# A change to a kernel

A Trainium2 kernel in Tile for eight cores. Each change is traced through the code before it is run; then its result is given, and at the end why.

## The inputs

From the reference program:

~~~python
D_MODEL = 1024
BATCH = 1
SEQ = 512
DEPTH = 1
SSM_HEADS = 16
SSM_HEAD_DIM = 64
SSM_D_INNER = SSM_HEADS * SSM_HEAD_DIM
SSM_GROUPS = 2
SSM_STATE = 128
SSM_CONV_DIM = SSM_D_INNER + 2 * SSM_GROUPS * SSM_STATE
GDN_HEADS = 8
GDN_HEAD_K = 128
GDN_HEAD_V = 128
GDN_K_DIM = GDN_HEADS * GDN_HEAD_K
GDN_V_DIM = GDN_HEADS * GDN_HEAD_V
GDN_QKV_DIM = 2 * GDN_K_DIM + GDN_V_DIM
CONV_K = 4
CHUNK = 64
FFN_HIDDEN = -(-8 * D_MODEL // (3 * 256)) * 256
EPS = 1e-6
IN_SPLIT_SIZES = (SSM_D_INNER, SSM_CONV_DIM, SSM_HEADS,
                  GDN_QKV_DIM, GDN_V_DIM, GDN_HEADS, GDN_HEADS,
                  D_MODEL, D_MODEL)
IN_DIM = sum(IN_SPLIT_SIZES)
IN_SPLIT_IDX = tuple(int(i) for i in np.cumsum(IN_SPLIT_SIZES)[:-1])
kernel_name = "hybrid_ssd_gdn_gated_merge_block"
_first_inputs = setup_float32
_narrow_inputs = setup_float32
~~~

## The kernel

This version passes the check below. Parts that the changes do not touch are left out, as marked.

~~~python
from concourse import mybir, bass
from concourse.alu_op_type import AluOpType as A
from concourse.replica_groups import PhysicalAddress, get_dma_mask_from_physical, logical_to_physical_core_id
F = mybir.ActivationFunctionType
BF = mybir.dt.bfloat16
F32 = mybir.dt.float32
SYNC = mybir.DependencyInfo(mybir.DependencyClass.Sync, mybir.DependencyReason.DATA)
NOSYNC = mybir.DependencyInfo(mybir.DependencyClass.NoSync, mybir.DependencyReason.SCHED_ONLY)
C_ZS, C_XS, C_B, C_C, C_DT = 0, 1024, 2048, 2304, 2560
C_Q, C_K, C_V = 2576, 3600, 4624
C_ZG, C_A, C_BETA = 5648, 6672, 6680
C_GS, C_GG = 6688, 7712
EPS = 1e-6
def input_shard_spec():
    ax = ("core_a", "core_b", "hbm")
    return {
        "ssm_dt_bias": (None, ax),
        "ssm_a_log": (None, ax),
        "ssm_d": (None, ax),
        "gdn_a_log": (None, ax),
        "gdn_dt_bias": (None, ax),
    }
def kernel(tc, ins, outs):
    nc = tc.nc
    V, S, PE, G = nc.vector, nc.scalar, nc.tensor, nc.gpsimd
    pid = nc.partition_id()
    grp = pid // 4
    out = outs[0]
    def nosync(after, before):
        tc.add_manual_dep(after.ins, before.ins.name, NOSYNC, reason="act table phase")
    with tc.sbuf_pool(name="sb", bufs=1) as sb, tc.psum_pool(name="ps", bufs=1) as ps:
        _n = [0]
        def T(shape, dt=BF, name=None, tag=None, bufs=1):
            _n[0] += 1
            if tag:
                return sb.tile(shape, dt, name=name or f"t{_n[0]}", tag=tag, bufs=bufs)
            return sb.tile(shape, dt, name=name or f"t{_n[0]}")
        def TB(shape, dt=BF, name=None):
            return T(shape, dt, name, tag="two_k", bufs=24)
        def TT(shape=(128, 512), dt=BF):
            return T(list(shape), dt, tag="tmp", bufs=5)
        def P(tag, shape, dt=F32, bufs=2):
            _n[0] += 1
            return ps.tile(shape, dt, name=f"p{_n[0]}", tag=tag, bufs=bufs)
# ... lines 45 to 50 left out
        HS = [128, 128, 96]
        actR = [T([HS[t], 8, 64], name=f"actR{t}") for t in range(3)]
        bcx = nc.dram_tensor("bcx", [8, 64, 512], BF, kind="Internal").ap()
        shared = [bcx] + [t[:] for t in (gsR, ggR, ysR, ygR, x2t, rall, *actR)]
        with tc.collective(replica_groups=[list(range(8))], shared_outs=shared, sems=15) as cc:
            def a2a(dst, src, sem):
                inc = cc.remote_dma_broadcast_einops(dst[:], src[:], remote_sem=cc.sems[sem], rearrange="R p S f -> S p R f")
                cc.wait_inc(cc.sems[sem], inc, acquire=[dst[:]])
            def ag(dst, src, sem, pat):
                inc = cc.remote_dma_broadcast_einops(dst[:], src[:], remote_sem=cc.sems[sem], repeat=pat)
                cc.wait_inc(cc.sems[sem], inc, acquire=[dst[:]])
            ident = T([128, 128], name="ident")
            ones = T([128, 128], name="ones")
            V.memset(ones[:], 1.0)
            G.affine_select(out=ident[:], in_=ones[:], pattern=[[1, 128]], compare_op=A.is_equal, fill=0.0,
                            base=0, channel_multiplier=-1)
            epsc = T([128, 2], F32, name="epsc")
            V.memset(epsc[:, 0:1], EPS)
            V.memset(epsc[:, 1:2], 128.0 * EPS * EPS)
            half = T([128, 4], F32, name="half")
            V.memset(half[:], 0.5)
            xt = [TB([128, 1024], name=f"x{c}") for c in range(4)]
            for c in range(4):
                nc.sync.dma_start(out=xt[c][:], in_=ins["x"][0, 128 * c:128 * (c + 1), :])
            nrow = T([8, 128], name="nrow")
            G.dma_start(out=nrow[:], in_=ins["norm_mix_w"][0].rearrange("(k p) -> k p", p=128))
            grow = T([4, 3, 128], name="grow")
            G.dma_start(out=grow[:], in_=ins["gdn_conv_w"][0].rearrange("t (b c) -> t b c", b=3)[:, :, bass.ds(pid * 128, 128)])
            scw, scb = ins["ssm_conv_w"][0], ins["ssm_conv_b"]
            brow = T([5, 128], name="brow")
            for h in range(2):
                G.dma_start(out=brow[0:4, h * 64:(h + 1) * 64], in_=scw[:, bass.ds(pid * 64 + 1024, 64)])
                G.dma_start(out=brow[4:5, h * 64:(h + 1) * 64], in_=scb[:, bass.ds(pid * 64 + 1024, 64)])
            win = ins["w_in"][0].rearrange("(k p) c -> p k c", p=128)
            w = {}
            def wload(nm, off):
                w[nm] = TB([128, 8, 128], name="w_" + nm)
                nc.sync.dma_start(out=w[nm][:], in_=win[:, :, bass.ds(off, 128)])
            wload("k", pid * 128 + C_K)
            wab = T([128, 8, 4], name="wab")
            nc.sync.dma_start(out=wab[:, :, 0:2], in_=win[:, :, bass.ds(pid * 2 + C_DT, 2)])
            nc.sync.dma_start(out=wab[:, :, 2:3], in_=win[:, :, bass.ds(pid + C_A, 1)])
            nc.sync.dma_start(out=wab[:, :, 3:4], in_=win[:, :, bass.ds(pid + C_BETA, 1)])
            bias4 = T([128, 3], name="bias4")
            alog = T([128, 3], name="alog")
            dcol = T([128, 1], name="dcol")
            nc.sync.dma_start(out=bias4[:, 0:2], in_=ins["ssm_dt_bias"][0:1, :].to_broadcast([128, 2]))
            nc.sync.dma_start(out=bias4[:, 2:3], in_=ins["gdn_dt_bias"][0:1, :].to_broadcast([128, 1]))
            nc.sync.dma_start(out=alog[:, 0:2], in_=ins["ssm_a_log"][0:1, :].to_broadcast([128, 2]))
            nc.sync.dma_start(out=alog[:, 2:3], in_=ins["gdn_a_log"][0:1, :].to_broadcast([128, 1]))
            w["bc"] = TB([128, 8, 64], name="w_bc")
            nc.sync.dma_start(out=w["bc"][:], in_=win[:, :, bass.ds(pid * 64 + C_B, 64)])
            wload("q", pid * 128 + C_Q)
            wload("v", pid * 128 + C_V)
            srow = T([5, 128], name="srow")
            G.dma_start(out=srow[0:4, :], in_=scw[:, bass.ds(pid * 128, 128)])
            G.dma_start(out=srow[4:5, :], in_=scb[:, bass.ds(pid * 128, 128)])
            wload("xs", pid * 128 + C_XS)
            wload("zs", pid * 128 + C_ZS)
            wload("zg", pid * 128 + C_ZG)
            lrow = T([17, 128], name="lrow")
            nc.sync.dma_start(out=lrow[0:8], in_=ins["norm_ffn_w"][0].rearrange("(k p) -> k p", p=128))
            nc.sync.dma_start(out=lrow[8:16], in_=ins["ssm_norm_w"][0].rearrange("(k p) -> k p", p=128))
            nc.sync.dma_start(out=lrow[16:17], in_=ins["gdn_norm_w"][:, :])
            wload("gs", pid * 128 + C_GS)
            nc.sync.dma_start(out=dcol[0:64, :], in_=ins["ssm_d"][:, 0:1].to_broadcast([64, 1]))
            nc.sync.dma_start(out=dcol[64:128, :], in_=ins["ssm_d"][:, 1:2].to_broadcast([64, 1]))
            wload("gg", pid * 128 + C_GG)
            xo = TB([128, 1024], name="xo")
            nc.sync.dma_start(out=xo[0:64], in_=ins["x"][0, bass.ds(pid * 64, 64), :])
            fwb = T([128, 256], name="fwb")
            for c in range(4):
                nc.sync.dma_start(out=fwb[c * 32:(c + 1) * 32, :],
                                  in_=ins["final_norm_w"][c * 256:(c + 1) * 256].unsqueeze(0).to_broadcast([32, 256]))
            bulk = []
            def bload(deep=4, **kw):
                d = nc.sync.dma_start(**kw)
                if len(bulk) >= deep:
                    tc.add_manual_dep(d.ins, bulk[-deep].ins.name, SYNC, reason="bound the queue ahead of the exchanges")
                bulk.append(d)
                return d
            wps, wpg, wo = (T([128, 8, 1024], name=n) for n in ("wps", "wpg", "wo"))
            for t, key in ((wps, "w_proj_ssm"), (wpg, "w_proj_gdn"), (wo, "w_out")):
                src = ins[key][0].rearrange("(k p) c -> p k c", p=128)
                for k in range(8):
                    bload(out=t[:, k], in_=src[:, k])
            wf = T([128, 8, 2, 352], name="wf")
            fsrc = ins["w_ffn_in"][0].rearrange("(k p) c -> p k c", p=128)
            for k in range(0, 8, 4):
                wfl2 = bload(out=wf[:, k:k + 4, 0, :], in_=fsrc[:, k:k + 4, bass.ds(pid * 352, 352)])
                wfl = bload(out=wf[:, k:k + 4, 1, :], in_=fsrc[:, k:k + 4, bass.ds(pid * 352 + 2816, 352)])
            tri = T([128, 128], name="tri")
            G.affine_select(out=tri[:], in_=ones[:], pattern=[[1, 128]], compare_op=A.is_ge, fill=0.0,
                            base=0, channel_multiplier=-1)
            neg = T([128, 128], name="neg")
            V.memset(neg[:], 0.0)
            G.affine_select(out=neg[:], in_=neg[:], pattern=[[1, 128]], compare_op=A.is_ge, fill=-1e30,
                            base=0, channel_multiplier=-1)
            lmask = []
            for l in range(7):
                b = 1 << l
                m = T([128, 128], name=f"lm{l}")
                mv = m[:].rearrange("p (n h r) -> p n h r", h=2, r=b)
                V.memset(m[:], 0.0)
                V.memset(mv[:, :, 1, :], -1.0)
                nb = 128 // (2 * b)
                G.affine_select(out=m[:], in_=m[:], pattern=[[-2 * b, nb], [0, 2 * b]], compare_op=A.is_ge, fill=0.0,
                                base=0, channel_multiplier=1)
                G.affine_select(out=m[:], in_=m[:], pattern=[[2 * b, nb], [0, 2 * b]], compare_op=A.is_ge, fill=0.0,
                                base=b - 1, channel_multiplier=-1)
                lmask.append(m)
            Pb, M = [None], [None]
            for l in range(1, 7):
                MP = TB([128, 2, 4, 128], name=f"MP{l}")
                G.memset(MP[:, 1], 0.0)
                Pb.append(MP[:, 1])
                M.append(MP[:, 0])
            ub = [T([128, 515], name=f"u{i}") for i in range(2)]
            ubc = T([128, 259], name="ubc")
            V.memset(ubc[0:64, 0:3], 0.0)
            for t in ub:
                V.memset(t[:, 0:3], 0.0)
            S.preload_act_table_set("natural_log_exp_and_others")
            def nv(i):
                return i.rearrange("p a b -> p (a b)")
            ss = T([128, 5], F32, name="ss")
            lnr, rst = T([128, 4], F32), T([128, 4], F32)
            junkA, junkV = TB([128, 1024]), TB([128, 1024])
            cols = T([128, 64], F32, name="cols")
            hT = T([128, 8, 512], name="hT")
            CW = {"q": 8, "k": 12, "v": 16, "bc": 20, "xs": 26}
            diag, hlast = {}, []
            def mkdiag(nm, eng):
                diag[nm] = T([128, 4, 128], name="dg_" + nm)
                for j in range(4):
                    cw = cols[:, CW[nm] + j:CW[nm] + j + 1]
                    if eng is V:
                        di = V.tensor_scalar(diag[nm][:, j, :], in0=ident[:], scalar1=cw, scalar2=None, op0=A.mult)
                        if hlast:
                            nosync(di, hlast[0])
                    else:
                        G.tensor_scalar(diag[nm][:, j, :], in0=ident[:], scalar1=cw, scalar2=1.0, op0=A.mult, op1=A.mult)
            def sqA(src, o):
                S.activation(junkA[:, 0:src.shape[1]], src, F.Square, accum_out=o)
            def sqV(src, o):
                V.scalar_tensor_tensor(junkV[:, 0:src.shape[1]], in0=src, scalar=1.0, in1=src, op0=A.mult, op1=A.mult, accum_out=o)
            def proj1(pm, nm, k):
                PE.matmul(pm[:], lhsT=w[nm][:, k, :], rhs=hT[:, k, :], start=(k == 0), stop=(k == 7))
            ENG = mybir.EngineType
            with tc.manual_schedule(engines={ENG.PE, ENG.DVE, ENG.Activation}):
                pwm = P("mm", [128, 512])
                def warm(n):
                    for _ in range(n):
                        PE.matmul(pwm[:], lhsT=xt[0][:, 0:128], rhs=xt[0][:, 0:512], start=True, stop=True)
                pts_ = [P("cA" if i < 2 else "cB", [128, 2, 4, 128], BF) for i in range(4)]
                pc = P("ms", [128, 64], BF)
                for c in range(4):
                    warm((2, 2, 1, 0)[c])
                    for k in range(8):
                        PE.transpose(pts_[k // 2][:, k % 2, c, :], xt[c][:, k * 128:(k + 1) * 128], ident[:])
                    if c == 2:
                        PE.transpose(pc[:, 0:8], nrow[:], ident[0:8, 0:8])
                warm(1)
                for b in range(3):
                    PE.transpose(pc[:, 8 + 4 * b:12 + 4 * b], grow[:, b, :], ident[0:4, 0:4])
                sqA(xt[0][:], ss[:, 0:1])
                sqA(xt[1][:], ss[:, 1:2])
                sqA(xt[3][:, 0:512], ss[:, 3:4])
                sqV(xt[2][:], ss[:, 2:3])
                V.tensor_copy(cols[:, 0:8], pc[:, 0:8])
                sqV(xt[3][:, 512:1024], ss[:, 4:5])
                V.tensor_tensor(ss[:, 3:4], ss[:, 3:4], ss[:, 4:5], op=A.add)
                pab = P("ms", [128, 4, 4])
                pmk = P("mm", [128, 512])
                def abproj(k):
                    for c in range(4):
                        PE.matmul(pab[:, c, :], lhsT=hT[:, k, c * 128:(c + 1) * 128], rhs=wab[:, k, :],
                                  start=(k == 0 and c == 0), stop=(k == 7), skip_group_check=True)
                rbf = T([128, 4], name="rbf")
                Rr = T([128, 512], name="Rr")
                for k in range(8):
                    src = nv(pts_[k // 2][:, k % 2])
                    if k % 2:
                        S.activation(hT[:, k, :], src, F.Copy, scale=cols[:, k:k + 1])
                    else:
                        hv = V.tensor_scalar(hT[:, k, :], in0=src, scalar1=cols[:, k:k + 1], scalar2=None, op0=A.mult)
                    if k == 1:
                        S.activation(lnr[:], ss[:, 0:4], F.Ln, scale=1.0 / 1024, bias=epsc[:, 0:1])
                        S.activation(rst[:], lnr[:], F.Exp, scale=-0.5)
                        V.tensor_copy(rbf[:], rst[:])
                    proj1(pmk, "k", k)
                    if k == 3:
                        pR = P("cA", [128, 4, 128])
                        for c in range(4):
                            PE.matmul(pR[:, c, :], lhsT=rbf[:, c:c + 1].to_broadcast([128, 128]), rhs=ident[:], start=True, stop=True)
                    if k >= 4:
                        abproj(k - 4)
                S.copy(Rr[:], nv(pR[:]))
                for k in range(4, 8):
                    abproj(k)
                PE.transpose(pc[:, 20:25], brow[:], ident[0:5, 0:5])
                V.tensor_copy(cols[:, 8:25], pc[:, 8:25])
                mkdiag("k", V)
                hlast.append(hv)
                ea = T([128, 3], F32)
                S.activation(ea[:], alog[:], F.Exp)
            man = tc.manual_schedule(engines={ENG.PE})
            man.__enter__()
            fillq = []
            def fill(n=1):
                for _ in range(n):
                    if fillq:
                        fillq.pop(0)()
            st = {}
            def f_proj(nm, post):
                def f(k):
                    if k == 0:
                        st[nm] = P("mm", [128, 512])
                    proj1(st[nm], nm, k)
                    if k == 7 and post is not None:
                        post(st[nm])
                return [lambda k=k: f(k) for k in range(8)]
            def f_conv(i, nm, post):
                def f(j):
                    if j == 0:
                        st["c" + nm] = P("ms" if nm == "k" else "mm", [128, 512])
                    PE.matmul(st["c" + nm][:], lhsT=diag[nm][:, j, :], rhs=ub[i][:, j:j + 512], start=(j == 0), stop=(j == 3))
                    if j == 3:
                        post(st["c" + nm])
                return [lambda j=j: f(j) for j in range(4)]
            def ucopy(i, pm, eng):
                return V.tensor_tensor(ub[i][:, 3:515], pm[:], Rr[:], op=A.mult)
            u4 = T([128, 4, 4], F32)
            V.tensor_tensor(u4[:], pab[:], rst[:].unsqueeze(2).to_broadcast([128, 4, 4]), op=A.mult)
            V.tensor_tensor(u4[:, :, 0:3], u4[:, :, 0:3], bias4[:].unsqueeze(1).to_broadcast([128, 4, 3]), op=A.add)
            u4i = V.tensor_scalar(u4[:, :, 3], in0=u4[:, :, 3], scalar1=-1.0, scalar2=None, op0=A.mult)
            nosync(ucopy(0, pmk, V), u4i)
            mkdiag("bc", V)
            mkdiag("q", G)
            bch = T([128, 1], F32)
            nosync(V.tensor_scalar(bch[:], in0=cols[:, 24:25], scalar1=0.5, scalar2=None, op0=A.mult), hv)
            pbc = P("mm", [128, 256])
            def bcproj(k):
                for hf in range(2):
                    PE.matmul(pbc[hf * 64:(hf + 1) * 64], lhsT=w["bc"][:, k, :], rhs=hT[:, k, hf * 256:(hf + 1) * 256],
                              start=(k == 0), stop=(k == 7), skip_group_check=True)
            for k in range(6):
                bcproj(k)
            ab3, en3, l3, sp3 = (T([128, 4, 4], F32) for _ in range(4))
            S.activation(ab3[:], u4[:], F.Abs)
            S.activation(en3[:], ab3[:], F.Exp, scale=-1.0)
            last_ln = S.activation(l3[:], en3[:], F.Ln, bias=1.0)
            pxt = S.preload_act_table_set("exp_and_others")
            nosync(pxt, last_ln)
            explist = []
            def xact(*a, **kw):
                i = S.activation(*a, **kw)
                nosync(i, pxt)
                explist.append(i)
                return i
            V.scalar_tensor_tensor(sp3[:], in0=u4[:], scalar=0.0, in1=l3[:], op0=A.max, op1=A.add)
            gv = T([128, 3, 4], F32, name="gv")
            V.scalar_tensor_tensor(gv[:], in0=sp3[:, :, 0:3].rearrange("p c h -> p h c"), scalar=-1.0,
                                   in1=ea[:].unsqueeze(2).to_broadcast([128, 3, 4]), op0=A.mult, op1=A.mult)
            ghi, glo = T([128, 3, 4]), T([128, 3, 4])
            V.tensor_copy(ghi[:], gv[:])
            V.tensor_tensor(glo[:], gv[:], ghi[:], op=A.subtract)
            beta = T([128, 4], F32)
            xact(beta[:], sp3[:, :, 3], F.Exp, scale=-1.0)
            late = []
            qf = f_proj("q", lambda pm: late.append(ucopy(1, pm, V)))
            KQ = T([128, 2, 512], name="KQ")
            def tsilu(dst, pcv):
                th = T([128, 512], F32, tag="f2k", bufs=2)
                xact(th[:], pcv[:], F.Tanh, scale=0.5)
                return V.scalar_tensor_tensor(dst, in0=th[:], scalar=1.0, in1=pcv[:], op0=A.add, op1=A.mult)
            for f in f_conv(0, "k", lambda pcv: tsilu(KQ[:, 0, :], pcv)):
                f()
            for k in (6, 7):
                bcproj(k)
            for hf in range(2):
                V.tensor_tensor(ubc[hf * 64:(hf + 1) * 64, 3:259], pbc[hf * 64:(hf + 1) * 64], Rr[hf * 64:(hf + 1) * 64, hf * 256:(hf + 1) * 256], op=A.mult)
            V.tensor_tensor(ubc[64:128, 0:3], pbc[0:64, 253:256], Rr[0:64, 253:256], op=A.mult)
            pg = P("cB", [128, 2, 12])
            for i, m in enumerate((tri, ones)):
                PE.matmul(pg[:, i, :], lhsT=m[:], rhs=nv(ghi[:]), start=True, stop=False)
                PE.matmul(pg[:, i, :], lhsT=m[:], rhs=nv(glo[:]), start=False, stop=True)
            EG, E = [None] * 2, [None] * 3
            def rows(h, tag):
                pr = P(tag, [128, 4, 128])
                for c in range(4):
                    PE.matmul(pr[:, c, :], lhsT=ghi[:, h, c:c + 1].to_broadcast([128, 128]), rhs=tri[:], start=(c == 0), stop=False,
                              skip_group_check=True)
                    PE.matmul(pr[:, c, :], lhsT=glo[:, h, c:c + 1].to_broadcast([128, 128]), rhs=tri[:], start=False, stop=True,
                              skip_group_check=True)
                return pr
            def decay(h, pr):
                PE.matmul(pr[:], lhsT=ident[:], rhs=neg[:].unsqueeze(1).to_broadcast([128, 4, 128]), start=False, stop=True,
                          skip_group_check=True)
                E[h] = T([128, 4, 128], name=f"E{h}")
                for c in range(4):
                    xact(E[h][:, c, :], pr[:, c, :], F.Exp, bias=ngc[:, h * 4 + c:h * 4 + c + 1])
            cc3 = T([128, 3, 12], F32, name="cc3")
            ngc = T([128, 12], F32)
# ... lines 355 to 357 left out
            V.tensor_tensor(cc3[:, 1, :], cc3[:, 2, :], cc3[:, 0, :], op=A.subtract)
            pr2 = rows(2, "cA")
            decay(2, pr2)
            silus = []
            pls = [None]
            mp1 = []
            def silu(o, i, **kw):
                if pls[0] is None:
                    pls[0] = S.preload_act_table_set("silu_and_others")
                    for a in explist + mp1:
                        nosync(pls[0], a)
                a = S.activation(o, i, F.Silu, **kw)
                nosync(a, pls[0])
                silus.append(a)
                return a
            vT, BT, CT, xsT = (T([128, 512], name=n) for n in ("vT", "BT", "CT", "xsT"))
            zg, zs = T([128, 512], name="zg"), T([128, 512], name="zs")
            pcb = P("ms", [128, 256])
            for j in range(4):
                PE.matmul(pcb[:], lhsT=diag["bc"][:, j, :], rhs=ubc[:, j:j + 256], start=(j == 0), stop=(j == 3))
            xth = T([128, 512], F32, tag="f2k", bufs=2)
            xh, th_ = xth[:, 0:256], xth[:, 256:512]
            xact(xh[:], pcb[:], F.Identity, scale=0.5, bias=bch[:, 0:1])
            xact(th_[:], xh[:], F.Tanh)
            bcs = T([64, 512], name="bcs")
# ... lines 383 to 388 left out
            for c in range(4):
                PE.matmul(pss[:, c:c + 1], lhsT=sqk[:, c * 128:(c + 1) * 128], rhs=ones[:, 0:1], start=True, stop=True)
            pk = P("cB", [128, 4, 128])
            for c in range(4):
# ... lines 393 to 396 left out
            ex3 = T([128, 3, 12], F32, name="ex3")
            xact(ex3[:], cc3[:], F.Exp)
            sse, rec, Dc, sqs = (T([128, 4], F32) for _ in range(4))
            V.tensor_scalar(sse[:], in0=pss[:], scalar1=4.0 * EPS, scalar2=None, op0=A.add)
            V.reciprocal(rec[:], sse[:])
            V.tensor_tensor(Dc[:], rec[:], beta[:], op=A.mult)
# ... lines 403 to 405 left out
            def b4(t):
                return t[:].unsqueeze(1).to_broadcast([128, 4, 128])
            M[0] = TT((128, 4, 128))
            V.tensor_tensor(M[0][:], AKk[:], b4(lmask[0]), op=A.mult)
            UT = TB([128, 2, 4, 128], name="UT")
            Ut, Tt = UT[:, 0], UT[:, 1]
            uti = V.tensor_tensor(Ut, M[0][:], b4(ident), op=A.add)
            defer = list(late)
            m1i = V.tensor_tensor(M[1], AKk[:], b4(lmask[1]), op=A.mult)
            nosync(m1i, uti)
            for hf in range(2):
                defer.append(V.scalar_tensor_tensor(bcs[:, hf * 256:(hf + 1) * 256], in0=th_[hf * 64:(hf + 1) * 64], scalar=1.0,
                                                    in1=xh[hf * 64:(hf + 1) * 64], op0=A.add, op1=A.mult))
            ag(bcx, bcs, 14, "R p f -> S R p f")
            bt_ = G.dma_start(out=BT[:], in_=bcx[bass.ds(grp * 2, 2)].rearrange("r p f -> (r p) f"))
            ct_ = G.dma_start(out=CT[:], in_=bcx[bass.ds(grp * 2 + 4, 2)].rearrange("r p f -> (r p) f"))
            for l in range(2, 7):
                mi = G.tensor_tensor(M[l], AKk[:], b4(lmask[l]), op=A.mult)
            p2 = P("cB", [128, 64], BF)
            PE.transpose(p2[:, 0:5], srow[:], ident[0:5, 0:5])
            PE.transpose(p2[:, 18:35], lrow[:], ident[0:17, 0:17])
            colc = [V.tensor_copy(cols[:, 26:31], p2[:, 0:5]), V.tensor_copy(cols[:, 38:55], p2[:, 18:35])]
            def egs(h, tag):
                pr = rows(h, tag)
                EG[h] = T([128, 512], name=f"EG{h}")
                xact(EG[h][:], nv(pr[:]), F.Exp)
                return pr
            pr0 = egs(0, "ms")
            TAG = ("cA", "cB")
            for hf in range(2):
                pt = P(TAG[hf], [128, 2, 128])
                for c in range(2):
                    PE.matmul(pt[:, c], lhsT=Ut[:, hf * 2 + c], rhs=ident[:], start=True, stop=True)
                tti = V.tensor_copy(Tt[:, hf * 2:hf * 2 + 2], pt[:])
            for i_ in defer:
                nosync(i_, tti)
            pr1 = egs(1, "ms")
            for nm in ("v", "xs"):
                mkdiag(nm, G)
            VK = T([128, 4, 2, 128], name="VK")
            kd, qn = T([128, 4, 128], name="kd"), T([128, 4, 128], name="qn")
# ... lines 447 to 450 left out
            for c in (1, 2, 3):
                G.tensor_scalar(dgq[:, c], in0=ident[:], scalar1=ex3[:, 0, 8 + c:9 + c], scalar2=1.0, op0=A.mult, op1=A.mult)
            vf = f_proj("v", lambda pm: ucopy(0, pm, S))
            fillq += vf[0:2]
            fillq += f_conv(1, "q", lambda pcv: tsilu(KQ[:, 1, :], pcv))
            fillq += vf[2:8]
            xf = f_proj("xs", lambda pm: ucopy(1, pm, S))
            fillq += xf[0:4]
            fillq += f_conv(0, "v", lambda pcv: silu(vT[:], pcv[:]))
            fillq += xf[4:8]
            def scaled(pm):
                t = T([128, 512], F32, tag="f2k", bufs=2)
                V.tensor_tensor(t[:], pm[:], Rr[:], op=A.mult)
                return t
            zf = f_proj("zs", lambda pm: silu(zs[:], scaled(pm)[:]))
            fillq += zf[0:2]
            fillq += f_conv(1, "xs", lambda pcv: silu(xsT[:], pcv[:], bias=cols[:, 30:31]))
            fillq += zf[2:8]
            zgi = []
            def zgpost(pm):
                silu(zg[:], scaled(pm)[:])
                zgi.append(G.tensor_scalar(zg[:], in0=zg[:], scalar1=cols[:, 54:55], scalar2=1.0, op0=A.mult, op1=A.mult))
            fillq += f_proj("zg", zgpost)
            fillq += f_proj("gs", None)
            fillq += f_proj("gg", None)
            def ev(ap3, b, odd):
                return ap3.rearrange("p c (n h r) -> p c n h r", h=2, r=b)[:, :, :, odd, :]
            for l in range(1, 7):
                b = 1 << l
                for hf in range(2):
                    hs = slice(hf * 2, hf * 2 + 2)
                    pp = P(TAG[hf], [128, 2, 64])
                    for c in range(2):
                        rhs = Tt[:, hf * 2 + c].rearrange("p (n h r) -> p n h r", h=2, r=b)[:, :, 0, :]
                        PE.matmul(pp[:, c], lhsT=M[l][:, hf * 2 + c], rhs=rhs, start=True, stop=True)
                    cp = S.copy(ev(Pb[l][:, hs], b, 0), pp[:].rearrange("p c (n r) -> p c n r", r=b))
                    if l == 1:
                        mp1.append(cp)
                if l == 1:
                    decay(0, pr0)
                    decay(1, pr1)
                fill(3)
                ptus = []
                for hf in range(2):
                    hs = slice(hf * 2, hf * 2 + 2)
                    ptu = P(TAG[hf], [128, 2, 2, 64])
                    for c in range(2):
                        cg = hf * 2 + c
                        if l < 6:
                            rhs = Pb[l][:, cg].rearrange("p (n h r) -> p n h r", h=2, r=b)[:, :, 0, :]
                            PE.matmul(ptu[:, 0, c], lhsT=Ut[:, cg], rhs=rhs, start=True, stop=True)
                    for c in range(2):
                        cg = hf * 2 + c
                        rhs = Ut[:, cg].rearrange("p (n h r) -> p n h r", h=2, r=b)[:, :, 1, :]
                        PE.matmul(ptu[:, 1, c], lhsT=Pb[l][:, cg], rhs=rhs, start=True, stop=True)
                    if l < 6:
                        tv = ev(Tt[:, hs], b, 0)
                        V.tensor_tensor(tv, ptu[:, 0].rearrange("p c (n r) -> p c n r", r=b), tv, op=A.add)
                    ptus.append(ptu)
                for hf in range(2):
                    hs = slice(hf * 2, hf * 2 + 2)
                    uv = ev(Ut[:, hs], b, 1)
                    uvi = V.tensor_tensor(uv, ptus[hf][:, 1].rearrange("p c (n r) -> p c n r", r=b), uv, op=A.add)
                if l == 1:
                    for i_ in colc:
                        nosync(i_, uvi)
                if l == 2:
                    pkn = P("ms", [128, 4, 128], BF)
                    for c in range(4):
                        PE.transpose(pkn[:, c, :], KQ[:, 0, c * 128:(c + 1) * 128], ident[:])
                    for c in range(4):
                        V.tensor_scalar(VK[:, c, 1, :], in0=pkn[:, c, :], scalar1=nege[:, c:c + 1], scalar2=None, op0=A.mult)
                        S.activation(kd[:, c, :], pkn[:, c, :], F.Copy, scale=kds[:, c:c + 1])
                if l == 3:
                    qsq = T([128, 512], name="qsq")
# ... lines 526 to 532 left out
                if l == 4:
                    pqn = P("ms", [128, 4, 128], BF)
                    for c in (1, 2, 3):
                        PE.transpose(pqn[:, c, :], KQ[:, 1, c * 128:(c + 1) * 128], ident[:])
                    S.copy(qn[:, 1:4], pqn[:, 1:4])
                    pbn = P("ms", [128, 4, 128], BF)
                    for c in range(4):
                        PE.transpose(pbn[:, c, :], BT[:, c * 128:(c + 1) * 128], ident[:])
                    Bn = T([128, 4, 128], name="Bn")
                    S.copy(Bn[:], pbn[:])
                if l == 5:
                    pvn = P("ms", [128, 4, 128], BF)
                    for c in range(4):
                        PE.transpose(pvn[:, c, :], vT[:, c * 128:(c + 1) * 128], ident[:])
# ... lines 547 to 571 left out
            XW = T([128, 4, 2, 128], name="XW")
# ... lines 573 to 605 left out
            Z = T([128, 3, 128], name="Z")
# ... lines 607 to 628 left out
            for d in (wfl2, wfl):
                tc.add_manual_dep(d.ins, ysi.ins.name, SYNC, reason="bulk load after the exchange")
# ... lines 631 to 648 left out
            def lact(*a, **kw):
                i = S.activation(*a, **kw)
                nosync(i, pl)
                return i
            e1s, sgt, sgl = {}, {}, []
            def gate_clamp(nm):
                e1s[nm] = T([128, 512], F32, tag="f2k", bufs=2)
                i = V.tensor_tensor(e1s[nm][:], st[nm][:], Rr[:], op=A.mult)
                V.tensor_scalar(e1s[nm][:], in0=e1s[nm][:], scalar1=-80.0, scalar2=None, op0=A.max)
                return i
            def gate_act(nm, dst, sem):
                e1 = e1s[nm]
                lact(e1[:], e1[:], F.Exp, scale=-1.0)
                lact(e1[:], e1[:], F.Ln, bias=1.0)
                sg = T([128, 8, 64], name="sg_" + nm)
                lact(nv(sg[:]), e1[:], F.Exp, scale=-1.0)
                a2a(dst, sg, sem)
            def gate_act1(nm):
                lact(e1s[nm][:], e1s[nm][:], F.Exp, scale=-1.0)
            def gate_ln(nm):
                lact(e1s[nm][:], e1s[nm][:], F.Ln, bias=1.0)
            def gate_sig(nm):
                sg = T([128, 8, 64], name="sg_" + nm)
                sgt[nm] = sg
                sgl.append(lact(nv(sg[:]), e1s[nm][:], F.Exp, scale=-1.0))
# ... lines 674 to 721 left out
            def tproj(wt, rhs, hf, tag):
                pm = P(tag, [128, 4, 64])
                for m in range(4):
                    for k in range(8):
                        mm = hf * 4 + m
                        first.append(PE.matmul(pm[:, m, :], lhsT=wt[:, k, mm * 128:(mm + 1) * 128], rhs=rhs(k), start=(k == 0), stop=(k == 7)))
                return pm
            wd = [[None] * 8 for _ in range(3)]
            dsrc = ins["w_ffn_down"][0].rearrange("(r h) c -> h r c", h=352)
            def wdload(i, gate=None, deep=4):
                t, r = (0, 2, 1)[i // 8], i % 8
                wd[t][r] = TB([128, 1024], name=f"wd{t}_{r}")
                d = bload(deep, out=wd[t][r][0:HS[t]], in_=dsrc[t * 128:t * 128 + HS[t], r])
                if gate is not None:
                    tc.add_manual_dep(d.ins, gate.ins.name, SYNC, reason="bulk load after the exchange")
# ... lines 737 to 763 left out
            def x2res(q):
                hf, m0 = q // 2, q % 2 * 2
                V.tensor_tensor(x2b[q][:], pms[q][:], xoT[:, q * 2:q * 2 + 2, :], op=A.add)
                V.tensor_tensor(sq2[:, q * 2:q * 2 + 2, :], x2b[q][:], x2b[q][:], op=A.mult)
            pms = [P("cA" if i < 2 else "cB", [128, 2, 64]) for i in range(4)]
            def wout(hf, m, ks):
                mm = hf * 4 + m
                for k in ks:
                    PE.matmul(pms[mm // 2][:, mm % 2, :], lhsT=wo[:, k, mm * 128:(mm + 1) * 128], rhs=mg[:, k, :],
                              start=(k == 0 and mm % 2 == 0), stop=(k == 7), skip_group_check=True)
# ... lines 774 to 791 left out
            def xk(k):
                return x2q[k // 2][:, k % 2].rearrange("p r f -> p (r f)")
            fl = []
            rf2 = T([128, 256], name="rf2")
            acts = [TT((128, 8, 64))[0:HS[t]] for t in range(3)]
            def silu(dst, src):
                i_ = S.activation(dst, src, F.Silu)
                nosync(i_, pl2)
                fl.append(i_)
# ... lines 801 to 866 left out
            def down(t, r, h):
                for c in range(4):
                    PE.matmul(pd[h][c * 32:(c + 1) * 32], lhsT=actR[t][:, r, h * 32:(h + 1) * 32],
                              rhs=wd[t][r][0:HS[t], c * 256:(c + 1) * 256], start=False, stop=(t == 1 and r == 7), skip_group_check=True)
# ... lines 871 to 874 left out
            def fsq(h):
                jk = TT((128, 256))
                sf = T([128, 1], F32)
                nosync(S.activation(jk[:], pd[h][:], F.Square, accum_out=sf[:]), pl3)
                sfs.append(sf)
            of = [T([128, 256], name=f"of{i}") for i in range(2)]
            def fnorm(h):
                pf = P("ms", [128, 1])
                PE.matmul(pf[:], lhsT=quad[:], rhs=sfs[h][:], start=True, stop=True)
                lf, rfin = T([128, 1], F32), T([128, 1], F32)
                S.activation(lf[:], pf[:], F.Ln, scale=1.0 / 1024, bias=epsc[:, 0:1])
                S.activation(rfin[:], lf[:], F.Exp, scale=-0.5)
                V.scalar_tensor_tensor(of[h][:], in0=pd[h][:], scalar=rfin[:], in1=fwb[:], op0=A.mult, op1=A.mult)
# ... lines 888 to 918 left out
~~~

## The check

Each version is built for the chip and then run in the instruction-level simulator with its race detector on. The run must end, and the outputs must be finite and agree with the reference within bounds. A version can fail by a data race, a semaphore race, a deadlock, NaN or inf, wrong values, a read of memory that it has not written, or a refusal by the build. The simulator fills memory that was never written with NaN and refuses most reads of bytes that still belong to an earlier tile. Tile gives a tile its slot at its first write; tiles of one tag take their slots in the order in which the code first writes them, while other ready work may be reordered; a deadlock over slots is found when the kernel is built. The race detector takes semaphore waits and drains, with what follows from them, as order. Queue order serves between TensorE's matmuls and transposes, except in the row-tile case below; on another engine it does not order a compute instruction's write after an earlier compute instruction's read, whatever the distance. It also counts as data races, when nothing orders them, two engines on one PSUM bank and 32-partition quadrant, reads included; two matmuls from different row tiles of one tiling mode into one bank and quadrant; and two Pool instructions in which different Q7 cores both read or both write the same 16 partitions, the cores being counted from each operand's start partition. A wait on an engine's compute instruction covers its earlier compute instructions. Most reads of SBUF or PSUM bytes last written under another tensor's name are refused, padding included.

## Change 1, to the kernel above

~~~diff
--- before.py
+++ after.py
@@ -73,14 +73,9 @@
             for c in range(4):
                 nc.sync.dma_start(out=xt[c][:], in_=ins["x"][0, 128 * c:128 * (c + 1), :])
             nrow = T([8, 128], name="nrow")
-            G.dma_start(out=nrow[:], in_=ins["norm_mix_w"][0].rearrange("(k p) -> k p", p=128))
+            nc.sync.dma_start(out=nrow[:], in_=ins["norm_mix_w"][0].rearrange("(k p) -> k p", p=128))
             grow = T([4, 3, 128], name="grow")
-            G.dma_start(out=grow[:], in_=ins["gdn_conv_w"][0].rearrange("t (b c) -> t b c", b=3)[:, :, bass.ds(pid * 128, 128)])
-            scw, scb = ins["ssm_conv_w"][0], ins["ssm_conv_b"]
-            brow = T([5, 128], name="brow")
-            for h in range(2):
-                G.dma_start(out=brow[0:4, h * 64:(h + 1) * 64], in_=scw[:, bass.ds(pid * 64 + 1024, 64)])
-                G.dma_start(out=brow[4:5, h * 64:(h + 1) * 64], in_=scb[:, bass.ds(pid * 64 + 1024, 64)])
+            nc.sync.dma_start(out=grow[:], in_=ins["gdn_conv_w"][0].rearrange("t (b c) -> t b c", b=3)[:, :, bass.ds(pid * 128, 128)])
             win = ins["w_in"][0].rearrange("(k p) c -> p k c", p=128)
             w = {}
             def wload(nm, off):
@@ -91,6 +86,11 @@
             nc.sync.dma_start(out=wab[:, :, 0:2], in_=win[:, :, bass.ds(pid * 2 + C_DT, 2)])
             nc.sync.dma_start(out=wab[:, :, 2:3], in_=win[:, :, bass.ds(pid + C_A, 1)])
             nc.sync.dma_start(out=wab[:, :, 3:4], in_=win[:, :, bass.ds(pid + C_BETA, 1)])
+            scw, scb = ins["ssm_conv_w"][0], ins["ssm_conv_b"]
+            brow = T([5, 128], name="brow")
+            for h in range(2):
+                nc.sync.dma_start(out=brow[0:4, h * 64:(h + 1) * 64], in_=scw[:, bass.ds(pid * 64 + 1024, 64)])
+                nc.sync.dma_start(out=brow[4:5, h * 64:(h + 1) * 64], in_=scb[:, bass.ds(pid * 64 + 1024, 64)])
             bias4 = T([128, 3], name="bias4")
             alog = T([128, 3], name="alog")
             dcol = T([128, 1], name="dcol")
@@ -103,8 +103,8 @@
             wload("q", pid * 128 + C_Q)
             wload("v", pid * 128 + C_V)
             srow = T([5, 128], name="srow")
-            G.dma_start(out=srow[0:4, :], in_=scw[:, bass.ds(pid * 128, 128)])
-            G.dma_start(out=srow[4:5, :], in_=scb[:, bass.ds(pid * 128, 128)])
+            nc.sync.dma_start(out=srow[0:4, :], in_=scw[:, bass.ds(pid * 128, 128)])
+            nc.sync.dma_start(out=srow[4:5, :], in_=scb[:, bass.ds(pid * 128, 128)])
             wload("xs", pid * 128 + C_XS)
             wload("zs", pid * 128 + C_ZS)
             wload("zg", pid * 128 + C_ZG)
@@ -147,6 +147,7 @@
             G.affine_select(out=neg[:], in_=neg[:], pattern=[[1, 128]], compare_op=A.is_ge, fill=-1e30,
                             base=0, channel_multiplier=-1)
             lmask = []
+            sel = []
             for l in range(7):
                 b = 1 << l
                 m = T([128, 128], name=f"lm{l}")
@@ -154,15 +155,16 @@
                 V.memset(m[:], 0.0)
                 V.memset(mv[:, :, 1, :], -1.0)
                 nb = 128 // (2 * b)
-                G.affine_select(out=m[:], in_=m[:], pattern=[[-2 * b, nb], [0, 2 * b]], compare_op=A.is_ge, fill=0.0,
+                si = G.affine_select(out=m[:], in_=m[:], pattern=[[-2 * b, nb], [0, 2 * b]], compare_op=A.is_ge, fill=0.0,
                                 base=0, channel_multiplier=1)
                 G.affine_select(out=m[:], in_=m[:], pattern=[[2 * b, nb], [0, 2 * b]], compare_op=A.is_ge, fill=0.0,
                                 base=b - 1, channel_multiplier=-1)
+                sel.append(si)
                 lmask.append(m)
-            Pb, M = [None], [None]
+            Pb, M, mpi = [None], [None], []
             for l in range(1, 7):
                 MP = TB([128, 2, 4, 128], name=f"MP{l}")
-                G.memset(MP[:, 1], 0.0)
+                mpi.append(G.memset(MP[:, 1], 0.0))
                 Pb.append(MP[:, 1])
                 M.append(MP[:, 0])
             ub = [T([128, 515], name=f"u{i}") for i in range(2)]
@@ -189,37 +191,43 @@
                         if hlast:
                             nosync(di, hlast[0])
                     else:
-                        G.tensor_scalar(diag[nm][:, j, :], in0=ident[:], scalar1=cw, scalar2=1.0, op0=A.mult, op1=A.mult)
+                        di = G.tensor_scalar(diag[nm][:, j, :], in0=ident[:], scalar1=cw, scalar2=1.0, op0=A.mult, op1=A.mult)
+                return di
             def sqA(src, o):
                 S.activation(junkA[:, 0:src.shape[1]], src, F.Square, accum_out=o)
             def sqV(src, o):
                 V.scalar_tensor_tensor(junkV[:, 0:src.shape[1]], in0=src, scalar=1.0, in1=src, op0=A.mult, op1=A.mult, accum_out=o)
             def proj1(pm, nm, k):
                 PE.matmul(pm[:], lhsT=w[nm][:, k, :], rhs=hT[:, k, :], start=(k == 0), stop=(k == 7))
+            def ucopy(i, pm, eng):
+                return V.tensor_tensor(ub[i][:, 3:515], pm[:], Rr[:], op=A.mult)
             ENG = mybir.EngineType
             with tc.manual_schedule(engines={ENG.PE, ENG.DVE, ENG.Activation}):
-                pwm = P("mm", [128, 512])
+                pwm = P("mm", [128, 4, 128])
                 def warm(n):
                     for _ in range(n):
-                        PE.matmul(pwm[:], lhsT=xt[0][:, 0:128], rhs=xt[0][:, 0:512], start=True, stop=True)
+                        PE.matmul(pwm[:], lhsT=ones[:], rhs=ones[:].unsqueeze(1).to_broadcast([128, 4, 128]), start=True, stop=True)
                 pts_ = [P("cA" if i < 2 else "cB", [128, 2, 4, 128], BF) for i in range(4)]
                 pc = P("ms", [128, 64], BF)
+                warm(6)
                 for c in range(4):
-                    warm((2, 2, 1, 0)[c])
                     for k in range(8):
                         PE.transpose(pts_[k // 2][:, k % 2, c, :], xt[c][:, k * 128:(k + 1) * 128], ident[:])
-                    if c == 2:
-                        PE.transpose(pc[:, 0:8], nrow[:], ident[0:8, 0:8])
-                warm(1)
+                    if c in (1, 2):
+                        warm(1)
+                PE.transpose(pc[:, 0:8], nrow[:], ident[0:8, 0:8])
                 for b in range(3):
                     PE.transpose(pc[:, 8 + 4 * b:12 + 4 * b], grow[:, b, :], ident[0:4, 0:4])
+                warm(3)
                 sqA(xt[0][:], ss[:, 0:1])
                 sqA(xt[1][:], ss[:, 1:2])
-                sqA(xt[3][:, 0:512], ss[:, 3:4])
+                sqA(xt[3][:], ss[:, 3:4])
                 sqV(xt[2][:], ss[:, 2:3])
-                V.tensor_copy(cols[:, 0:8], pc[:, 0:8])
-                sqV(xt[3][:, 512:1024], ss[:, 4:5])
-                V.tensor_tensor(ss[:, 3:4], ss[:, 3:4], ss[:, 4:5], op=A.add)
+                V.tensor_copy(cols[:, 0:20], pc[:, 0:20])
+                mkk = mkdiag("k", G)
+                mkq = mkdiag("q", G)
+                nosync(sel[3], mkk)
+                nosync(mpi[0], mkq)
                 pab = P("ms", [128, 4, 4])
                 pmk = P("mm", [128, 512])
                 def abproj(k):
@@ -228,29 +236,30 @@
                                   start=(k == 0 and c == 0), stop=(k == 7), skip_group_check=True)
                 rbf = T([128, 4], name="rbf")
                 Rr = T([128, 512], name="Rr")
+                def evV(k):
+                    return V.tensor_scalar(hT[:, k, :], in0=nv(pts_[k // 2][:, k % 2]), scalar1=cols[:, k:k + 1], scalar2=None, op0=A.mult)
+                def evS(k):
+                    S.activation(hT[:, k, :], nv(pts_[k // 2][:, k % 2]), F.Copy, scale=cols[:, k:k + 1])
+                for k in (0, 1, 2):
+                    evV(k)
+                S.activation(lnr[:], ss[:, 0:4], F.Ln, scale=1.0 / 1024, bias=epsc[:, 0:1])
+                S.activation(rst[:], lnr[:], F.Exp, scale=-0.5)
+                V.tensor_copy(rbf[:], rst[:])
+                for k in (3, 5):
+                    evS(k)
+                for k in (4, 6, 7):
+                    hv = evV(k)
                 for k in range(8):
-                    src = nv(pts_[k // 2][:, k % 2])
-                    if k % 2:
-                        S.activation(hT[:, k, :], src, F.Copy, scale=cols[:, k:k + 1])
-                    else:
-                        hv = V.tensor_scalar(hT[:, k, :], in0=src, scalar1=cols[:, k:k + 1], scalar2=None, op0=A.mult)
-                    if k == 1:
-                        S.activation(lnr[:], ss[:, 0:4], F.Ln, scale=1.0 / 1024, bias=epsc[:, 0:1])
-                        S.activation(rst[:], lnr[:], F.Exp, scale=-0.5)
-                        V.tensor_copy(rbf[:], rst[:])
                     proj1(pmk, "k", k)
                     if k == 3:
                         pR = P("cA", [128, 4, 128])
                         for c in range(4):
                             PE.matmul(pR[:, c, :], lhsT=rbf[:, c:c + 1].to_broadcast([128, 128]), rhs=ident[:], start=True, stop=True)
-                    if k >= 4:
-                        abproj(k - 4)
                 S.copy(Rr[:], nv(pR[:]))
-                for k in range(4, 8):
+                k0 = ucopy(0, pmk, V)
+                for k in range(8):
                     abproj(k)
-                PE.transpose(pc[:, 20:25], brow[:], ident[0:5, 0:5])
-                V.tensor_copy(cols[:, 8:25], pc[:, 8:25])
-                mkdiag("k", V)
+                warm(1)
                 hlast.append(hv)
                 ea = T([128, 3], F32)
                 S.activation(ea[:], alog[:], F.Exp)
@@ -278,24 +287,16 @@
                     if j == 3:
                         post(st["c" + nm])
                 return [lambda j=j: f(j) for j in range(4)]
-            def ucopy(i, pm, eng):
-                return V.tensor_tensor(ub[i][:, 3:515], pm[:], Rr[:], op=A.mult)
             u4 = T([128, 4, 4], F32)
             V.tensor_tensor(u4[:], pab[:], rst[:].unsqueeze(2).to_broadcast([128, 4, 4]), op=A.mult)
             V.tensor_tensor(u4[:, :, 0:3], u4[:, :, 0:3], bias4[:].unsqueeze(1).to_broadcast([128, 4, 3]), op=A.add)
             u4i = V.tensor_scalar(u4[:, :, 3], in0=u4[:, :, 3], scalar1=-1.0, scalar2=None, op0=A.mult)
-            nosync(ucopy(0, pmk, V), u4i)
-            mkdiag("bc", V)
-            mkdiag("q", G)
             bch = T([128, 1], F32)
-            nosync(V.tensor_scalar(bch[:], in0=cols[:, 24:25], scalar1=0.5, scalar2=None, op0=A.mult), hv)
             pbc = P("mm", [128, 256])
             def bcproj(k):
                 for hf in range(2):
                     PE.matmul(pbc[hf * 64:(hf + 1) * 64], lhsT=w["bc"][:, k, :], rhs=hT[:, k, hf * 256:(hf + 1) * 256],
                               start=(k == 0), stop=(k == 7), skip_group_check=True)
-            for k in range(6):
-                bcproj(k)
             ab3, en3, l3, sp3 = (T([128, 4, 4], F32) for _ in range(4))
             S.activation(ab3[:], u4[:], F.Abs)
             S.activation(en3[:], ab3[:], F.Exp, scale=-1.0)
@@ -326,7 +327,12 @@
                 return V.scalar_tensor_tensor(dst, in0=th[:], scalar=1.0, in1=pcv[:], op0=A.add, op1=A.mult)
             for f in f_conv(0, "k", lambda pcv: tsilu(KQ[:, 0, :], pcv)):
                 f()
-            for k in (6, 7):
+            pcb5 = P("cA", [128, 8], BF)
+            PE.transpose(pcb5[:, 0:5], brow[:], ident[0:5, 0:5])
+            nosync(V.tensor_copy(cols[:, 20:25], pcb5[:, 0:5]), u4i)
+            V.tensor_scalar(bch[:], in0=cols[:, 24:25], scalar1=0.5, scalar2=None, op0=A.mult)
+            mkdiag("bc", V)
+            for k in range(8):
                 bcproj(k)
             for hf in range(2):
                 V.tensor_tensor(ubc[hf * 64:(hf + 1) * 64, 3:259], pbc[hf * 64:(hf + 1) * 64], Rr[hf * 64:(hf + 1) * 64, hf * 256:(hf + 1) * 256], op=A.mult)
~~~

### Trace

1. The diff, hunk by hunk.
- Loads: `nrow`, `grow`, `brow`, `srow` move from the Pool queue to `nc.sync`; `brow` now follows `wab`.
- Masks: `sel` records the first `affine_select` of each `lm{l}`; `mpi` records the `G.memset(MP[:, 1], 0.0)` of MP1 to MP6 (tag `two_k`, 24 slots).
- Helpers: `mkdiag` returns its last instruction; `ucopy` moves up.
- Opening: `pwm` becomes [128, 4, 128] fed from `ones`. The `pc` transposes move behind all the x transposes, `sqA` takes the whole of `xt[3]`, and `cols[:, 0:20]` is copied at once. Diagonal k goes to Pool and diagonal q, already there, moves up, with `nosync(sel[3], mkk)` and `nosync(mpi[0], mkq)`.
- Evacuation: V takes k = 0, 1, 2, 4, 6, 7 and S takes 3, 5; `ucopy(0, pmk, V)` enters the manual block; all `abproj` follow `proj1`.
- Later: the brow transpose goes to `pcb5` (tag `cA`), followed by `cols[:, 20:25]`, `bch`, the bc diagonal and all eight `bcproj`.

2. Loads. `nrow` is [8,128], `grow` [4,3,128], `brow` and `srow` [5,128], with unchanged sources. The sync queue already loads `lrow` from `norm_ffn_w` in the same pattern. The Trainium skill says that HWDGE cannot cast, so the conv inputs must have the tile's dtype. Their dtype is not printed, although `x` and `w_in` already reach BF tiles through sync. Nothing printed shows a cast.

3. `pwm`. 4×128 fp32 is 2 KiB, one bank. `ones[:].unsqueeze(1).to_broadcast([128, 4, 128])` gives 512 columns, and `neg` is already fed that way. `V.memset(ones[:], 1.0)` writes the bytes. The output has no reader. Legal.

4. `pc` and `cols`. Are columns 0:20 all written before the copy? `pc[:, 0:8]` comes from nrow; `8 + 4 * b` for b = 0, 1, 2 gives 8:12, 12:16, 16:20. The counts 8 and 4 are even, so the pairwise writes of 2-byte transposes stay in place. `CW` has q at 8, k at 12 and v at 16, matching the three blocks. All twenty columns are there before `V.tensor_copy(cols[:, 0:20], pc[:, 0:20])`.

5. `ss`. `sqA(xt[3][:], ss[:, 3:4])` squares 1024 columns into `junkA`, which is 1024 wide. Column 4 is now unwritten. The only printed read is `ss[:, 0:4]`, so that column goes unread.

6. PSUM tags, two slots each.
- `cA`: pts_[0], pts_[1], pR, pcb5, pr2. pR needs evV(0) and evV(1), which V performs before `rbf`. pcb5 needs evV(2) and evS(3). pr2 takes pR's slot after `S.copy(Rr[:], ...)`.
- `ms`: pc, pab, then the k convolution, which needs pc freed; its last reader is the `cols[:, 0:20]` copy.
- `mm`: pwm, pmk, pbc; pwm ends with the last `warm(1)`, before bcproj on PE.

No PSUM tag closes a cycle.

7. Evacuation order. Can V and S meet in one bank? pts_[1] has V at k = 2 and S at k = 3; pts_[2] has S at k = 5 and V at k = 4. Tile serializes same-bank pairs of engines within one tensor, so V's k = 4 waits for S's k = 5. S reaches k = 5 through Ln and Exp, which need `ss` and `epsc`, and through k = 3, which needs `cols` and V's k = 2. PE at k = 3 waits for `rbf`, which V writes before k = 4. The chain ends with no loop back.

8. `pcb5`. The transpose writes five BF columns, an odd count, so the half-word of column 5 becomes zero. The reader takes `pcb5[:, 0:5]`, so this is harmless. `cols[:, 20:25]` precedes `bch` and `mkdiag("bc", V)` in the code, and the read dependencies hold them. The later order `nosync(V.tensor_copy(...), u4i)` points to an earlier instruction.

9. `nosync(sel[3], mkk)`. sel[3] is an early mask selection, and it now starts after the last k diagonal. Does mkk need lm3? It needs `ident` and `cols`. `ident` comes from its own selection, and `cols` from pc on V. The lm3 tile has its own tag, and apart from the second selection its readers come much later. A backward edge of this kind is not new: `wfl2` already waits for the later `ysi`. This edge closes no cycle.

10. `nosync(mpi[0], mkq)`. mpi[0] is the first write of MP1, made by `TB`, so of tag `two_k`. Count the tag in code order: x0 to x3 (4), the nine printed w tiles (13), xo (14), fwb (15), MP1 to MP6 (21), junkA (22), junkV (23). With 24 slots there is no shortage, so the question is order alone.

11. What must precede mkq? Its four `G.tensor_scalar` read `cols[:, 8:12]`, written by `V.tensor_copy(cols[:, 0:20], pc[:, 0:20])`. That copy sits in `tc.manual_schedule(engines={ENG.PE, ENG.DVE, ENG.Activation})`, which keeps V's instructions as written. Directly before it on V stands `sqV(xt[2][:], ss[:, 2:3])`, whose output is `junkV[:, 0:src.shape[1]]`, the first write of junkV.

12. What must precede junkV's first write? Tiles of one tag are first written in the order in which the code writes them. MP1's memset stands in the loop before the manual block, so junkV (23) waits for MP1 (16), and junkA (22) does too. The chain is: MP1 memset waits for mkq; mkq waits for the `cols` copy; that copy waits for sqV on V; sqV's junkV waits in its tag for MP1. The chain returns to its start.

13. Could a free slot break it? There is room, but the order of first writes within the tag does not depend on a free slot. Could V put the copy ahead of sqV? The manual block fixes V's order. In the code before the change, the memsets waited for nothing in the manual block, so MP1 to MP6 could come first. Only the new edge turns that order into a loop.

14. Remaining places. `ucopy(0, pmk, V)` reads `Rr`, written by S just before it in code; V waits for S, and S waits for pR on PE, in line. `diag["k"]` is filled by Pool before the k convolution through the tracked dependency. Each `mkdiag` on Pool starts input and output at partition 0, so the cores agree. The bodies that call `qf` are left out; its `mm` tile follows pbc only if they run later, and nothing rests on that.

15. Weighing. Values, banks and written bytes hold in the printed lines. The one fault is the order loop over `two_k`, closed by `nosync(mpi[0], mkq)` together with sqV on V ahead of the `cols` copy. It does not depend on timing and would be met while the kernel is built, before any instruction runs. The residual doubt is how strictly the manual order and the tag order bind. The forecast is a deadlock found at the build.

Verdict before the run: it deadlocks (chance of passing: 30 in 100).

### Result

The version deadlocked.

~~~text
concourse.bass_interp.DeadlockException: Deadlock detected!
Core 0, ins I-220, InstDMACopy from kernel.py::127 deadlocked waiting for instruction I-984, InstTensorTensor from kernel.py::633 to complete in instruction I-220
Core 0, ins I-221, InstDMACopy from kernel.py::127 deadlocked waiting for instruction I-984, InstTensorTensor from kernel.py::633 to complete in instruction I-221
Core 0, ins I-221, InstDMACopy from kernel.py::127 deadlocked waiting for instruction I-220, InstDMACopy from kernel.py::127 to start in instruction I-221
Core 0, ins I-247, InstTensorScalarAffineSelect from kernel.py::158 deadlocked waiting for instruction I-354, InstTensorScalarPtr from kernel.py::194 to start in instruction I-247
Core 0, ins I-248, InstTensorScalarAffineSelect from kernel.py::160 deadlocked waiting for instruction I-247, InstTensorScalarAffineSelect from kernel.py::158 to complete in instruction I-248
Core 0, ins I-265, InstMemset from kernel.py::167 deadlocked waiting for instruction I-359, InstTensorScalarPtr from kernel.py::194 to start in instruction I-265
Core 0, ins I-267, InstMemset from kernel.py::167 deadlocked waiting for instruction I-265, InstMemset from kernel.py::167 to start in instruction I-267
Core 0, ins I-269, InstMemset from kernel.py::167 deadlocked waiting for instruction I-267, InstMemset from kernel.py::167 to start in instruction I-269
Core 0, ins I-273, InstMemset from kernel.py::167 deadlocked waiting for ins
~~~

## Trying a fix

Step 12 found it: I-265 is MP1's memset (167), held by I-359, the last q diagonal (194); I-267 and I-269 queue behind. The message is cut before sqV. Repair: write `junkA` and `junkV` ahead of MP1 in code order, so `nosync(mpi[0], mkq)` can stay.

~~~diff
--- before.py
+++ after.py
@@ -163,9 +163,4 @@
                 lmask.append(m)
             Pb, M, mpi = [None], [None], []
-            for l in range(1, 7):
-                MP = TB([128, 2, 4, 128], name=f"MP{l}")
-                mpi.append(G.memset(MP[:, 1], 0.0))
-                Pb.append(MP[:, 1])
-                M.append(MP[:, 0])
             ub = [T([128, 515], name=f"u{i}") for i in range(2)]
             ubc = T([128, 259], name="ubc")
@@ -227,4 +222,9 @@
                 mkk = mkdiag("k", G)
                 mkq = mkdiag("q", G)
+                for l in range(1, 7):
+                    MP = TB([128, 2, 4, 128], name=f"MP{l}")
+                    mpi.append(G.memset(MP[:, 1], 0.0))
+                    Pb.append(MP[:, 1])
+                    M.append(MP[:, 0])
                 nosync(sel[3], mkk)
                 nosync(mpi[0], mkq)
~~~

The squares write junkA and junkV before MP1 in code, so their tag order no longer waits for Pool, and the edge to mkq points forward. Tag two_k still holds 23 tiles at that point, and M and Pb are used only later. The edge on sel[3] closes no loop, since lm3 has its own slot. A fault hidden in the moved loads or in left-out lines remains possible but less likely than a pass. Chance of passing: 84 in 100.

The patched version passed the check.

The run confirms that with `junkA` and `junkV` written ahead of MP1 in code the loop is gone, and that `nosync(sel[3], mkk)` and the moved loads can stay; the patched version was not run on a chip. The patch cures the fault for the check and keeps both edges of the change. It gives up only the early place of the six memsets in the code. Whether moving only some of them would do was not run. The count of 23 tiles given with the patch is one too high: `fwb` is made by `T` without a tag, so the printed lines put 22 tiles in `two_k` up to that point, and lines 45 to 50 are left out.

## Why change 1 failed

The deciding rule is the checker's statement that tiles of one tag are first written in code order; a free slot does not relax it.

Before the change the memset loop stood at the same place, ahead of `junkA` and `junkV`, but it waited for nothing in the manual block, so the same tag order was harmless. The link through `sqV` rests on this rule and the printed code, not on a printed line of the message.

On a chip. The build stops while the instructions are being ordered, so no program exists and nothing reaches a chip.

The trace in hindsight. The forecast of a deadlock was right. Steps 10 to 12 decided it through the order of the tag, but the numbers in steps 10 and 12 are off by one. Step 10 counts `fwb`, which `T([128, 256], name="fwb")` makes without a tag. Among the printed lines MP1 to MP6 are 15 to 20, `junkA` is 21 and `junkV` is 22. The order of MP1 before `junkV` is the same, so the forecast does not change.

Step 15's doubt about how strictly the orders bind is answered as far as the run goes: the patched version differs only in where the MP tiles are created and first written, and it passed. No printed line of the message shows the manual order of V binding. Step 9's reading of `nosync(sel[3], mkk)` is borne out, since the patched version keeps that edge; the waits printed for the lm3 selections are then a consequence. Step 2's doubt about the unprinted dtype of the moved loads is settled as far as the check goes, because the patched version keeps them. Step 14 left the calls of `qf` open and rested nothing on them.

To carry over. When an ordering edge delays the first write of a tile in a shared tag, list the tiles of that tag that come later in the code, and check that nothing the edge waits for depends on one of their first writes, even where slots are free.
